# A change to a kernel

A Trainium2 kernel in Tile. Each change is traced through the code before it is run; then its result is given, and at the end why.

## The inputs

From the reference program:

~~~python
D_MODEL = 1024
BATCH = 1
SEQ = 256
DEPTH = 2
CTX_LEN = 256
GRID_W = 64
N_BRANCH = 3
BRANCH_W = D_MODEL // 2
RET_HEADS = 4
RET_DK = BRANCH_W // RET_HEADS
DIFF_HEADS = 4
DIFF_DV = BRANCH_W // DIFF_HEADS
DIFF_DQK = DIFF_DV // 2
MLP_GROUPS = 4
MLP_GW = BRANCH_W // MLP_GROUPS
CHUNK = 128
RET_CHUNK = 128
Q_BLOCK = 128
ROPE_BASE = 10000.0
EPS = 1e-6
KV_SIZES = (BRANCH_W, BRANCH_W, BRANCH_W, BRANCH_W)
REST_SIZES = (BRANCH_W,) * 7 + (N_BRANCH * D_MODEL,)
IN_SIZES = KV_SIZES + REST_SIZES
KV_COLS = 4 * BRANCH_W
IN_COLS = KV_COLS + 7 * BRANCH_W + N_BRANCH * D_MODEL
HEAD_DIM = 64
SB_HEADS = 8
FOX_HEADS = 8
DSA_HEADS = 8
DSA_KV_HEADS = 2
DSA_GROUP = DSA_HEADS // DSA_KV_HEADS
IDX_HEADS = 4
IDX_DIM = 64
BRANCH_WIDTH = SB_HEADS * HEAD_DIM
D_FF = 4 * D_MODEL
ROPE_THETA = 500000.0
ROT_DIM = HEAD_DIM // 4
TOPK_MAX = 256
NORM_EPS = 1e-6
COL_TOTAL = sum(COL_SIZES)
COL_SPLITS = tuple(sum(COL_SIZES[:i + 1]) for i in range(len(COL_SIZES) - 1))
def setup_inputs(seed=0):
    out = dict(first_inputs(seed))
    for name, value in second_inputs(seed + 1).items():
        if name != "x":
            out[name + "_2"] = value
    return out
def setup_inputs(seed=0):
    import zlib
    import numpy as np
    out = dict(_drawn_inputs(seed))
    spreads = {}
    factors = {'diff_lambda_k': 4.013, 'g_mix_2': 2.68, 'g_final_2': 2.712}
    for name, (base, spread) in spreads.items():
        noise = np.random.default_rng([zlib.crc32(name.encode()), seed]).standard_normal(out[name].shape)
        drawn = base * np.exp(spread * noise) if base else spread * noise
        out[name] = jnp.asarray(drawn.astype(out[name].dtype))
    for name, factor in factors.items():
        out[name] = (out[name] * factor).astype(out[name].dtype)
    return out
~~~

## The kernel

This version passes the check below. Parts that the changes do not touch are left out, as marked.

~~~python
import math
from collections import deque
from contextlib import ExitStack
import numpy as np
import concourse.bass as bass
import concourse.tile as tile
from concourse import mybir
from concourse._compat import with_exitstack
F32 = mybir.dt.float32
F32R = mybir.dt.float32r
I32 = mybir.dt.int32
AF = mybir.ActivationFunctionType
ALU = mybir.AluOpType
AX = mybir.AxisListType
P = 128
D = 1024
KT = D // P
DEPTH = 2
EPS = 1e-6
NEG = -1.0e30
GONE = -3.0e38
LAG0, LAGB, LAGK, LAG1, LAGU, LAGD, NTOK = 3, 5, 5, 4, 4, 4, 1
RK, RV, DK, DV, RQ, RG, DQ, DG, MU, MV, MG = range(11)
GATE_RET, GATE_MLP, GATE_DIFF = 11, 13, 15
ORDER1 = [MG, MU, MV, RK, RV, RQ, RG, DK, DV, DQ, DG]
MERGE1 = ((1, GATE_MLP), (0, GATE_RET), (2, GATE_DIFF))
KCQI, QC, QA, KA, VA, QB, KB, VB, GL = range(9)
TAIL = -1
# ... lines 29 to 34 left out
    def rope(dim):
        n = dim // 4
        inv = (np.float32(10000.0) ** (-np.arange(n, dtype=np.float32) / np.float32(n))).astype(np.float32)
        t = np.arange(256)
        row = (t // 64).astype(np.float32)
        col = (t % 64).astype(np.float32)
        ang = np.concatenate([row[:, None] * inv, col[:, None] * inv], axis=-1).astype(np.float64)
        return np.cos(ang), np.sin(ang)
# ... lines 43 to 73 left out
CONSTS, COFF = make_consts()
@with_exitstack
def two_block_kernel(ctx: ExitStack, tc: tile.TileContext, A, out):
    nc = tc.nc
    pe, dve, act, pool, sp = nc.tensor, nc.vector, nc.scalar, nc.gpsimd, nc.sync
    RSE = dve
    def wait(n):
        for _ in range(n):
            yield
    LFY = 6
    GB = 2
    GP = 2
    SLOW = [1, 5]
    cp = ctx.enter_context(tc.tile_pool(name="cp", bufs=1))
    bp = ctx.enter_context(tc.tile_pool(name="bp", bufs=24))
    kp = ctx.enter_context(tc.tile_pool(name="kp", bufs=41))
    tp = ctx.enter_context(tc.tile_pool(name="tp", bufs=2))
    mmp = ctx.enter_context(tc.tile_pool(name="mmp", bufs=4, space=bass.MemoryType.PSUM))
    smp = ctx.enter_context(tc.tile_pool(name="smp", bufs=4, space=bass.MemoryType.PSUM))
    cnt = [0]
    def nm(s):
        cnt[0] += 1
        return f"{s}_{cnt[0]}"
    def T(pool_, shape, tag, dtype=F32, bufs=None):
        kw = {} if bufs is None else {"bufs": bufs}
        return pool_.tile(shape, dtype, name=nm(tag), tag=tag, **kw)
    def t2(shape, dtype=F32):
        return T(kp, shape, "k2", dtype)
    def t4(shape, dtype=F32):
        return T(bp, shape, "k4", dtype)
    def mm_bank():
        return mmp.tile([P, 512], F32, name=nm("mm"), tag="mm")
    def sm_bank():
        return smp.tile([P, 512], F32, name=nm("sm"), tag="sm")
    cst = cp.tile([P, CONSTS.shape[1]], F32, name="cst")
    EARLY = COFF["sel"][0] + COFF["sel"][1]
    def C(name):
        o, w = COFF[name]
        return cst[:, o:o + w]
# ... lines 113 to 115 left out
        def __init__(self, gen):
            self.gen = gen
            self.done = False
        def step(self):
            try:
                next(self.gen)
            except StopIteration:
                self.done = True
        def finish(self):
            while not self.done:
                self.step()
    def spawn(gen):
        t = Task(gen)
        tasks.append(t)
        return t
    RATE = [2]
    def tick():
        for _ in range(min(RATE[0], len(tasks))):
            t = tasks.popleft()
            t.step()
            if not t.done:
                tasks.append(t)
    def serial(*gens):
        for g in gens:
            yield from g
    def after(ts):
        while any(not t.done for t in ts):
            yield
    def join(ts):
        while any(not t.done for t in ts):
            for t in ts:
                if not t.done:
                    t.step()
        for t in ts:
            if t in tasks:
                tasks.remove(t)
    units = []
    slow = set()
    def slowly():
        slow.update(range(len(units) + SLOW[0], len(units) + SLOW[1]))
# ... lines 156 to 193 left out
    def load_to(n):
        for i in range(state["dma"], min(len(units), n)):
            raws[i] = t4([P, 2, 512])
            sp.dma_start(raws[i], units[i])
            state["dma"] = i + 1
    def split_task(n, eng=dve):
        for i in range(state["split"], min(len(units), n)):
            state["split"] = i + 1
            if i in unsplit:
                continue
            r = raws.pop(i)
            h = t4([P, 2, 512], F32R)
            lo = t4([P, 2, 512], F32R)
            act.activation(h, r, AF.Copy)
            yield
            (pool if i in slow else eng).tensor_tensor(lo, r, h.bitcast(F32), op=ALU.subtract)
            splits[i] = (h, lo)
    def split_to(n, eng=dve):
        run(split_task(n, eng))
    def advance():
        load_to(state["use"] + 6)
        split_to(state["use"] + 3)
    def next_unit(ahead=True):
        if ahead:
            advance()
        w = splits.pop(state["use"])
        state["use"] += 1
        return w
    def raw_unit():
        w = raws.pop(state["use"])
        state["use"] += 1
        return w
    def mm3(ps, lh, ll, rh, rl, start, stop):
        pe.matmul(ps, lh, rh, start=start, stop=False)
        pe.matmul(ps, lh, rl, start=False, stop=False)
        pe.matmul(ps, ll, rh, start=False, stop=stop)
    def split(h, lo, src, scale=None):
        if scale is None:
            act.activation(h, src, AF.Copy)
            dve.tensor_tensor(lo, src, h.bitcast(F32), op=ALU.subtract)
        else:
            act.activation(h, src, AF.Copy, scale=scale)
            dve.scalar_tensor_tensor(lo, src, scale, h.bitcast(F32), op0=ALU.mult, op1=ALU.subtract)
    class Acts:
        def __init__(self, wide):
            self.wide, self.t = wide, {}
        def dst(self, tb, g):
            if self.wide:
                k = (tb // 2, g)
                if k not in self.t:
                    self.t[k] = (t4([P, 4, 256], F32R), t4([P, 4, 256], F32R))
                sl = slice(tb % 2 * P, (tb % 2 + 1) * P)
                return tuple(x[:, :, sl] for x in self.t[k])
            self.t[tb, g] = (t2([P, 4, P], F32R), t2([P, 4, P], F32R))
            return self.t[tb, g]
        def pair(self, s, g):
            self.dst(2 * s, g)
            return self.t[s, g]
        def stat(self, tb):
            def get(kt):
                if self.wide:
                    sl = slice(tb % 2 * P, (tb % 2 + 1) * P)
                    return tuple(x[:, kt % 4, sl] for x in self.t[tb // 2, kt // 4])
                return tuple(x[:, kt % 4] for x in self.t[tb, kt // 4])
            return get
        def mov(self, kt):
            return tuple(x[:, kt % 4] for x in self.t[0, kt // 4])
# ... lines 261 to 263 left out
        ps, w = {}, {}
# ... lines 265 to 287 left out
    def projT(nk, hT, evac, bank=mm_bank):
        ps = {}
        for u in range(nk):
            wh, wl = next_unit()
            for cb in range(4):
                if u == 0:
                    ps[cb] = bank()
                for k in range(2):
                    kt = 2 * u + k
                    s = slice(cb * P, (cb + 1) * P)
                    mm3(ps[cb][:, :256], wh[:, k, s], wl[:, k, s], *hT.mov(kt),
                        start=(kt == 0), stop=(kt == 2 * nk - 1))
                if u == nk - 1:
                    evac(cb, ps.pop(cb))
                tick()
    def rsqrt(v, n, eng=dve):
# ... lines 304 to 307 left out
        for e in (13.0 / 27.0, 4.0 / 9.0, 1.0 / 3.0):
# ... lines 309 to 317 left out
            else:
                dve.tensor_tensor(t, y, y, op=ALU.mult)
                dve.tensor_tensor(t, t, v, op=ALU.mult)
            dve.scalar_tensor_tensor(y, t, s3, y, op0=ALU.subtract, op1=ALU.mult, reverse0=True)
        return y
    def small(n, tag="small"):
        return T(tp, [P, 8], tag, bufs=12)[:, :n]
    def sum_sq(x, sq, i=0, n=1):
        for c in range(2):
            act.activation(t2([P, 512]), x[c], AF.Square, accum_out=sq[:, c * n + i:c * n + i + 1])
    def rms_scale(sq, n=1, eng=dve):
        v = small(n)
        eng.tensor_tensor(v, sq[:, 0:n], sq[:, n:2 * n], op=ALU.add)
        eng.tensor_scalar(v, v, 1.0 / D, EPS, op0=ALU.mult, op1=ALU.add)
        return rsqrt(v, n, eng)
    def transposed4(src):
        ps = sm_bank().rearrange("p (a b) -> p a b", a=4)
        for k in range(4):
            pe.transpose(ps[:, k], src[:, k * P:(k + 1) * P], ident)
        return ps
    def transposed_quarter(xn, p):
        ps = sm_bank().rearrange("p (k t) -> p k t", k=2)
        for k in range(2):
            for i in range(2):
                kt = 2 * p + k
                pe.transpose(ps[:, k, i * P:(i + 1) * P], xn[i][kt // 4][:, kt % 4 * P:(kt % 4 + 1) * P], ident)
        return ps
    def affine(hT, s, p, ps, mods, on_act, eng=dve):
        hh, hl = (x[:, 2 * (p % 2):2 * (p % 2) + 2] for x in hT.pair(s, p // 2))
        tmp = t2([P, 2, 256])
        for k in range(2):
# ... lines 349 to 354 left out
        yield
        act.activation(hh, tmp, AF.Copy)
        yield
        eng.tensor_tensor(hl, tmp, hh.bitcast(F32), op=ALU.subtract)
    def transpose_half(hT, tb, g, src, scale=None):
        ps = transposed4(src)
        yield
        split(*hT.dst(tb, g), ps, scale)
    begin = len(nc.cur_bb.bb.instructions)
    def pin():
        last = {}
        for i in nc.cur_bb.bb.instructions[begin:]:
            e = i.engine
            if e in last:
                tc.add_manual_dep(i, last[e].name, mybir.DependencyInfo(
                    mybir.DependencyClass.NoSync, mybir.DependencyReason.DATA), reason="pin")
            last[e] = i
    def run(gen):
        for _ in gen:
            pass
    def halves(src):
        x = [t2([P, 512]) for _ in range(2)]
        for c in range(2):
            sp.dma_start(x[c], src[:, c * 512:(c + 1) * 512])
        return x
    def load_x(tb):
        return halves(A["x"][tb * P:(tb + 1) * P] if tb < 2 else A["ctx"][(tb - 2) * P:(tb - 1) * P])
    cT = cp.tile([P, KT, 2], F32, name="cT")
# ... lines 383 to 386 left out
    gpre = cp.tile([P, DEPTH, KT], F32, name="gpre")
    sp.dma_start(gpre, A["g_pre"])
    bmodT = cp.tile([P, DEPTH, 24], F32, name="bmodT")
    sp.dma_start(bmodT, A["b_modT"])
    posi = cp.tile([P, 2], I32, name="posi")
    sp.dma_start(posi, A["positions"].rearrange("o (t p) -> p (o t)", p=P))
    bfb = cp.tile([P, DEPTH, 8], F32, name="bfb")
# ... lines 394 to 399 left out
    th = cp.tile([P, KT, 2], F32, name="th")
    act.activation(th, cT, AF.Tanh, scale=0.5)
    dve.tensor_scalar(th, th, 0.5, 0.5, op0=ALU.mult, op1=ALU.add)
    dve.tensor_tensor(c32[:, :, 0:2], th, cT, op=ALU.mult)
    def load_g(ap):
        return halves(ap.partition_broadcast(P))
    def update_affine(x, osb, sqo, hT, s, mods):
# ... lines 407 to 421 left out
        for p in range(0, 4, 2):
            ps = [transposed_quarter(xn, p + k) for k in range(2)]
            yield
            g = [affine(hT, s, p + k, ps[k], mods, k == 1, pool if s else dve) for k in range(2)]
            for _ in range(3):
                for x in g:
                    next(x, None)
                yield
    def norm_g(x, hT, tb, g):
        sq = small(2)
        sum_sq(x, sq)
        rs = rms_scale(sq, 1, RSE)
        for c in range(2):
            xn = t2([P, 512])
            dve.scalar_tensor_tensor(xn, x[c], rs, g[c], op0=ALU.mult, op1=ALU.mult)
            yield from transpose_half(hT, tb, c, xn)
    sel = C("sel")
    def modulation0(mods, p):
        ps = sm_bank()
# ... lines 441 to 446 left out
        rows = t2([P, 512])
        act.activation(rows, ps, AF.Copy)
        yield
        for j in range(4):
            pe.matmul(ps[:, 2 * j:2 * j + 2], rows[:, j * P:(j + 1) * P], sel, start=True, stop=True)
        src = ps[:, 0:8].rearrange("p (a k s) -> p a s k", a=2, k=2)
        b = bmodT[:, 0, 0:16].rearrange("p (a k) -> p a k", a=2)[:, :, None, 2 * p:2 * p + 2]
        shift, scale = (mods[:, :, 1 - a, 2 * p:2 * p + 2] for a in range(2))
# ... lines 455 to 457 left out
        dve.scalar_tensor_tensor(scale, scale, 1.0, g, op0=ALU.add, op1=ALU.mult)
    def mod_dots(l, b0, nb, streams, res, pause):
        sb = []
        for s in range(streams):
            x, t = t4([P, D]), t4([P, D])
            sp.dma_start(x, A["c_rows"][s].partition_broadcast(P))
            act.activation(t, x, AF.Tanh, scale=0.5)
# ... lines 465 to 468 left out
        for i in range(nb + 1):
            if i < nb:
                ws[i] = t4([P, D])
                sp.dma_start(ws[i], A["w_modT"][l, b0 + i])
            if i:
                w = ws.pop(i - 1)
                for s in range(streams):
                    o = w if s == streams - 1 else t4([P, D])
                    dve.tensor_tensor_reduce(o, w, sb[s], 0.5, 0.0, op0=ALU.mult, op1=ALU.add,
                                             accum_out=res[:, s, i - 1:i])
# ... lines 479 to 482 left out
    def modulation_task(l, mods):
        res = T(tp, [P, 2, 16], "mres", bufs=1)
        yield from mod_dots(l, 0, 16, 2, res, 5)
        for s in range(2):
            dve.tensor_copy(mods[:, s, 1], res[:, s, 0:KT])
            dve.scalar_tensor_tensor(mods[:, s, 0], res[:, s, KT:2 * KT], 1.0, gpre[:, l],
                                     op0=ALU.add, op1=ALU.mult)
    def gates_task(l, gg):
# ... lines 491 to 494 left out
        for s in range(n):
            for c in range(2):
# ... lines 497 to 502 left out
                dve.tensor_tensor(gg[s][c], pt, gpost[c], op=ALU.mult)
    h_acts = Acts(True)
    def first_group(evac):
        mods0 = T(tp, [P, 2, 2, KT], "mods")
        xn = [[None, None] for _ in range(4)]
        rs = {}
        def norms(s):
            sq = small(4)
            for i in range(2):
                sum_sq(xs0[2 * s + i], sq, i, 2)
            rs[s] = rms_scale(sq, 2)
        def scaled(tb, c, eng):
            o = xn[tb][c] = t2([P, 512])
            eng.tensor_scalar(o, xs0[tb][c], rs[tb // 2][:, tb % 2:tb % 2 + 1], None, op0=ALU.mult)
        def transposed(s, p):
            return transposed_quarter(xn[2 * s:2 * s + 2], p)
        def modulated(p, xT):
            g = [affine(h_acts, s, p, xT[s], mods0, s == 1) for s in xT]
            for _ in range(3):
                for x in g:
                    next(x, None)
        acc = [mm_bank() for _ in range(4)]
        w = {}
        def products(p, tb):
            a = h_acts.stat(tb)
            wh, wl = w[p]
            for k in range(2):
                kt = 2 * p + k
                mm3(acc[tb], *a(kt), wh[:, k], wl[:, k], start=(kt == 0), stop=(kt == KT - 1))
        norms(0)
        for tb in range(2):
            scaled(tb, 0, dve)
        for p in range(4):
# ... lines 536 to 551 left out
            if p == 0:
                split_to(5, pool)
            run(m)
            modulated(p, xT)
            if p == 0:
                w[0] = next_unit(False)
                norms(1)
                for tb in range(2, 4):
                    scaled(tb, 0, dve)
                for tb in range(4):
                    scaled(tb, 1, pool)
            split_to(5 * p + 6)
            if p < 3:
                w[p + 1] = next_unit(False)
            for tb in range(p == 1 and 3 or 2, 4 if p else 0):
                products(p - 1, tb)
        for tb in range(4):
# ... lines 569 to 572 left out
    NG = DEPTH * 8
    lgx = cp.tile([P, NG], F32, name="lgx")
    lg = cp.tile([P, NG], F32, name="lg")
    nlg = cp.tile([P, NG], F32, name="nlg")
    lq = cp.tile([P, DEPTH, 2, 64], F32, name="lq")
    lk = cp.tile([P, DEPTH, 2, 64], F32, name="lk")
    le = cp.tile([P, DEPTH, 2], F32, name="le")
    lam = cp.tile([P, DEPTH], F32, name="lam")
    nlam = cp.tile([P, DEPTH], F32, name="nlam")
    LAM_INIT = [0.8 - 0.6 * math.exp(-0.3 * l) for l in range(DEPTH)]
    wsT = cp.tile([P, DEPTH, 4, P], F32, name="wsT")
    bsT = cp.tile([P, DEPTH, 4], F32, name="bsT")
    posf = cp.tile([P, 2], F32, name="posf")
    ang = cp.tile([P, 2, 8], F32, name="ang")
    kk = cp.tile([P, 2, 8], F32, name="kk")
    rt = cp.tile([P, 2, 4, 8], F32, name="rt")
    def positions(x):
# ... lines 590 to 593 left out
        RND = 12582912.0
# ... lines 595 to 601 left out
        PI = 3.1415925
# ... lines 603 to 609 left out
    def load_consts(x):
        for t in (cst[:, EARLY:], lgx, lq[:, 0, 0], lk[:, 0, 0], wsT[:, 0, 0], bsT[:, 0]):
            dve.tensor_copy(t[:, 0:1], x[:, 0:1])
        sp.dma_start(cst[:, EARLY:], A["consts"][:, EARLY:])
        sp.dma_start(lgx, A["ret_decay"].partition_broadcast(P))
        sp.dma_start(lq, A["lam_q"].partition_broadcast(P).rearrange("p (a b c) -> p a b c", a=2, b=2))
        sp.dma_start(lk, A["lam_k"].partition_broadcast(P).rearrange("p (a b c) -> p a b c", a=2, b=2))
        sp.dma_start(wsT, A["mlp_ws"])
        sp.dma_start(bsT, A["mlp_bs"])
# ... lines 619 to 638 left out
        act.activation(e, a, AF.Exp, scale=-1.0)
# ... lines 640 to 651 left out
    def block1_layer(l, hT, xin, t_norm):
# ... lines 653 to 678 left out
        def silu2():
            st = {}
            def ev(tb, ps):
                o = t2([P, 512])
                act.activation(o, ps, AF.Tanh, scale=0.5)
                dve.scalar_tensor_tensor(o, o, 1.0, ps, op0=ALU.add, op1=ALU.mult)
                st[tb] = o
            return st, ev
        def rope(ps, tb, table, half):
# ... lines 688 to 698 left out
            dve.tensor_tensor(tv[:, :, 1], z4[:, :, 0],
                              tab[:, None, 1, :].to_broadcast([P, nh // 2, half]), op=ALU.mult)
            pool.tensor_tensor(o, o, tt, op=ALU.add)
            return o
        def copy_tile(ps, scale=None):
            o = t2([P, 512])
            if scale is None:
                act.activation(o, ps, AF.Copy)
            else:
                act.activation(o, ps, AF.Copy, scale=scale)
            return o
        ob = {}
# ... lines 711 to 719 left out
        def ev_mu(tb, ps):
            g = smg[tb]
            dve.tensor_tensor(g, ps, g, op=ALU.mult)
            ug[tb] = g
# ... lines 724 to 727 left out
        def mlp_task(tb, vn):
            yield from wait(2)
            ps = sm_bank().rearrange("p (a b) -> p a b", a=4)
            for g in range(4):
                pe.matmul(ps[:, g], wsT[:, l, g], vn[:, g * P:(g + 1) * P], start=True, stop=True)
            yield
            o = t2([P, 4, P])
            dve.tensor_tensor(o, ps, bsT[:, l, :, None].to_broadcast([P, 4, P]), op=ALU.add)
            o = o.rearrange("p a b -> p (a b)")
            pool.tensor_tensor(o, o, ug[tb], op=ALU.mult)
            ob[1, tb] = (o, 0.5)
        def ev_mv(tb, ps):
            st = T(tp, [P, 6], "bnst", bufs=4)
            dve.bn_stats(st, ps)
            mv = small(2)
            dve.bn_aggr(mv, st)
            v = small(1)
            dve.tensor_scalar(v, mv[:, 1:2], EPS, None, op0=ALU.add)
            rs = rsqrt(v, 1)
            vn = t2([P, 512])
            dve.tensor_scalar(vn, ps, mv[:, 0:1], rs, op0=ALU.subtract, op1=ALU.mult)
            t_mlp.append(spawn(mlp_task(tb, vn)))
# ... lines 750 to 754 left out
        join(([t_tab] if l == 0 else []) + t_norm)
        ktok, kT, qT, qfT, qbT, rv = {}, {}, {}, {}, {}, {}
        t_rk, t_rq, t_st = [], [], []
        def rk_task(tb, k):
            yield from wait(2)
            ps = transposed4(k)
            yield
            o = t2([P, 4, P])
            act.activation(o, ps, AF.Copy)
            kT[tb] = o
        def ev_rk(tb, ps):
            if tb < 2:
                k = rope(ps, tb, "rope_rk", 64)
            else:
                k = copy_tile(ps, scale=128 ** -0.5)
                ktok[tb] = k
            if tb < 2 or not last:
                t_rk.append(spawn(rk_task(tb, k)))
        proj(4, allt, ev_rk)
        join([t_tab])
        S = t4([P, 4, 2, P])
        vds = {}
        def ev_rv(tb, ps):
            v = copy_tile(ps)
            rv[tb] = v
            if tb >= 2:
                vd = t4([P, 4, 2, P])
                for s in range(2):
                    dve.tensor_tensor(vd[:, :, s], ps.rearrange("p (a b) -> p a b", a=4),
                                      dec[:, tb - 2, s, :, None].to_broadcast([P, 4, P]), op=ALU.mult)
                vds[tb] = vd
        proj(4, allt, ev_rv)
        def state_task():
            for hh in range(2):
                ps = sm_bank().rearrange("p (a s b) -> p a s b", a=2, s=2)
                for h2 in range(2):
                    h = 2 * hh + h2
                    for jb in range(2):
                        pe.matmul(ps[:, h2], ktok[2 + jb][:, h * P:(h + 1) * P], vds[2 + jb][:, h],
                                  start=(jb == 0), stop=(jb == 1))
                yield
                act.activation(S[:, 2 * hh:2 * hh + 2], ps, AF.Copy)
        t_st.append(spawn(state_task()))
        def rq_task(tb, q):
# ... lines 799 to 801 left out
            o = t2([P, 4, P])
            act.activation(o, ps, AF.Copy)
            qT[tb] = o
            if tb < 2:
                for s, dst in ((0, qfT), (1, qbT)):
                    o2 = t2([P, 4, P])
                    for h in range(4):
# ... lines 809 to 812 left out
        def ev_rq(tb, ps):
            q = rope(ps, tb, "rope_rq", 64) if tb < 2 else copy_tile(ps)
            t_rq.append(spawn(rq_task(tb, q)))
# ... lines 816 to 819 left out
        def ret_task(tb):
# ... lines 821 to 825 left out
            for h2 in range(2):
                ps = sm_bank().rearrange("p (a j b) -> p a j b", a=2, j=2)
                for a in range(2):
                    for jb in range(2):
                        pe.matmul(ps[:, a, jb], kT[s0 + jb][:, 2 * h2 + a], qT[tb][:, 2 * h2 + a],
                                  start=True, stop=True)
                yield
                sd = t2([P, 2, 2, P])
# ... lines 834 to 837 left out
                for a in range(2):
# ... lines 839 to 843 left out
                    if tb < 2:
                        pe.matmul(pos, qfT[tb][:, h], S[:, h, 0], start=False, stop=False)
                        pe.matmul(pos, qbT[tb][:, h], S[:, h, 1], start=False, stop=True)
                yield
                act.activation(o1[:, 2 * h2:2 * h2 + 2], po[:, 0:256].rearrange("p (a b) -> p a b", a=2), AF.Copy)
                for a in range(2):
                    jk = T(tp, [P, P], "jk", bufs=2)
# ... lines 851 to 861 left out
        t_ret = [spawn(serial(*[ret_task(tb) for tb in t])) for t in (((2, 0), (3, 1)) if not last else ((0,), (1,)))]
        kdT = [(t4([P, 2, 512], F32R), t4([P, 2, 512], F32R)) for _ in range(2)]
        def key_slice(tb):
            kb = (tb + 2) % 4
            return slice(kb * P, (kb + 1) * P)
        t_dk = []
        def dk_task(tb, k):
            yield from wait(2)
            ps = transposed4(k)
            yield
            for i in range(2):
                kh, kl = (x[:, :, key_slice(tb)] for x in kdT[i])
                split(kh, kl, ps[:, 2 * i:2 * i + 2])
        def ev_dk(tb, ps):
            k = rope(ps, tb, "rope_dd", 32) if tb < 2 else copy_tile(ps)
            t_dk.append(spawn(dk_task(tb, k)))
        proj(4, allt, ev_dk)
        dv = {}
        def ev_dv(tb, ps):
            dv[tb] = copy_tile(ps)
        proj(4, allt, ev_dv)
        dq = {}
        def ev_dq(tb, ps):
            dq[tb] = rope(ps, tb, "rope_dd", 32) if tb < 2 else copy_tile(ps)
# ... lines 886 to 888 left out
        def diff_task(tb):
            nkb = 4 if tb < 2 else 2
            nk = nkb * P
            yield from after(t_dk)
            qh, ql = t2([P, 4, P], F32R), t2([P, 4, P], F32R)
            ps = transposed4(dq[tb])
            yield
            split(qh, ql, ps)
            yield
            r0s = small(4)
            for h in range(4):
                ex = []
                st = small(8)
                ps = [sm_bank()[:, :nk] for _ in range(2)]
                kh, kl = (x[:, h % 2, :nk] for x in kdT[h // 2])
                for i, (a, b) in enumerate(((qh, kh), (qh, kl), (ql, kh))):
                    for m in range(2):
                        r = slice(64 * m, 64 * m + 64)
                        pe.matmul(ps[m], a[r, h], b[r], start=(i == 0), stop=(i == 2))
                yield
# ... lines 909 to 926 left out
                aT = t2([P, 512])
                act.activation(aT[:, :nk], pt[:, :nk], AF.Copy)
                yield
                po = sm_bank()
# ... lines 931 to 951 left out
        y = {}
        yT = Acts(False)
        waits = {0: t_ret, 1: t_mlp, 2: t_diff}
        gg = [[None, None] for _ in range(ntb // 2)]
        for bi, (b, _) in enumerate(MERGE1):
            if bi == GB:
                t_gate = spawn(gates_task(l, gg))
            def oT(tb):
                o, scale = ob.pop((b, tb))
                ps = transposed4(o)
                yield
                oh = t2([P, 4, P], F32R)
                ol = t2([P, 4, P], F32R)
                split(oh, ol, ps, scale)
                ob[b, tb] = (oh, ol)
            merge(b, bi, full, waits[b], oT, lambda tb: ob.pop((b, tb)), y, yT if bi == 2 else None)
# ... lines 968 to 971 left out
        new = {tb: load_x(tb) if l == 0 else xin[tb] for tb in range(ntb)}
        nxt = Acts(True)
        later = []
        def ev_out(c, tb, ps):
# ... lines 976 to 1002 left out
    def merge(b, bi, full, waits, oT, operands, y, yT):
        for c in range(2):
            gt = {}
            def ev_gate(tb, ps):
                t = t2([P, 512])
                act.activation(t, ps, AF.Tanh, scale=0.5)
                gt[tb] = t
# ... lines 1010 to 1019 left out
            def ev_o(tb, ps):
                t = gt.pop(tb)
                dve.scalar_tensor_tensor(t, t, 1.0, ps, op0=ALU.add, op1=ALU.mult)
                if bi == 0:
                    y[tb, c] = t
                    return
                ys = y[tb, c]
                if yT is None:
                    pool.tensor_tensor(ys, ys, t, op=ALU.add)
                else:
                    dve.tensor_tensor(ys, ys, t, op=ALU.add)
                    run(transpose_half(yT, tb, c, y.pop((tb, c)), scale=0.5))
            proj(2, acts, ev_o)
    h_acts, xb, t_norm = block1_layer(0, h_acts, None, [])
    h_acts, xb, _ = block1_layer(1, h_acts, xb, t_norm)
    xb = [xb[0], xb[1]]
    SHE, SLE = pool, pool
    tri = cp.tile([P, 2, P], F32R, name="tri")
    dve.tensor_copy(tri[:, 0], C("negge"))
    dve.tensor_copy(tri[:, 1], C("negone"))
    pairs = cp.tile([P, 4, P], F32R, name="pairs")
    dve.tensor_copy(pairs, C("pair")[:, :, None].to_broadcast([P, 4, P]))
    def prope(z, nh, tb):
        ta = T(tp, [P, 8, 16], "pr_a", bufs=2)[:, :nh]
        tb_ = T(tp, [P, 8, 16], "pr_b", bufs=2)[:, :nh]
        cs = rt[:, tb, None, 0:2, :].rearrange("p o a f -> p o (a f)").to_broadcast([P, nh, 16])
        dve.tensor_tensor(ta, z[:, :, 0:16], cs, op=ALU.mult)
        dve.tensor_tensor(tb_[:, :, 0:8], z[:, :, 8:16], rt[:, tb, None, 2, :].to_broadcast([P, nh, 8]), op=ALU.mult)
        dve.tensor_tensor(tb_[:, :, 8:16], z[:, :, 0:8], rt[:, tb, None, 3, :].to_broadcast([P, nh, 8]), op=ALU.mult)
        dve.tensor_tensor(z[:, :, 0:16], ta, tb_, op=ALU.add)
    def attend(tb, pair, scores, bias, v, pT):
        S_ = P * (tb + 1)
        ps = sm_bank()[:, :2 * S_].rearrange("p (j s) -> p j s", j=2)
        scores(ps, tb, pair, S_)
        yield
        z = t2([P, 2, 256])[:, :, :S_]
        st = small(8)
        for j in range(2):
            dve.tensor_tensor_reduce(z[:, j], ps[:, j], bias(tb, 2 * pair + j), 1.0, -3.0e38,
                                     op0=ALU.add, op1=ALU.max, accum_out=st[:, j:j + 1])
        dve.tensor_scalar(st[:, 2:4], st[:, 0:2], -1.0, None, op0=ALU.mult)
        yield
        for j in range(2):
            act.activation(z[:, j], z[:, j], AF.Exp, bias=st[:, 2 + j:3 + j], accum_out=st[:, 4 + j:5 + j])
        yield
        dve.reciprocal(st[:, 6:8], st[:, 4:6])
        for j in range(2):
            dve.tensor_scalar(z[:, j], z[:, j], st[:, 6 + j:7 + j], None, op0=ALU.mult)
        yield
        pt = sm_bank()[:, :2 * S_].rearrange("p (j s) -> p j s", j=2)
        for j in range(2):
            for sb in range(tb + 1):
                pe.transpose(pt[:, j, sb * P:(sb + 1) * P], z[:, j, sb * P:(sb + 1) * P], ident)
        yield
        for j in range(2):
            o = pT[j][:, 0:P] if tb == 0 else pT[j][:, P:3 * P]
            (act.copy if j else dve.tensor_copy)(o, pt[:, j])
    def attend_out(pair, pT, vcols, dst):
        po = sm_bank()[:, :256]
        for j in range(2):
            o = po[j * 64:(j + 1) * 64]
            pe.matmul(o, vcols(0, 2 * pair + j), pT[j][:, 0:256], start=True, stop=False)
            pe.matmul(o[:, P:256], vcols(1, 2 * pair + j), pT[j][:, 256:384], start=False, stop=True)
        yield
        split(dst[pair // 2][0][:, pair % 2], dst[pair // 2][1][:, pair % 2], po)
    def block2_layer(l, hT):
        acts = {tb: hT.stat(tb) for tb in range(2)}
        brT = {}
        def branch(b):
            brT[b] = [(t2([P, 2, 256], F32R), t2([P, 2, 256], F32R)) for _ in range(2)]
        def zeros():
            t = t2([P, 2, 256])
            pool.memset(t, 0.0)
            return t
        kiD = zeros()
        kbdC = [zeros() for _ in range(2)]
        qiT = t2([P, 2, 256])
        vc = {}
        t_c = []
        def kcqi_task(tb, z):
            prope(z.rearrange("p (n f) -> p n f", f=64)[:, 0:6], 6, tb)
            k2 = t2([P, 2, 2, 64])
            dve.tensor_copy(k2, z[:, 0:P].rearrange("p (g f) -> p g f", g=2)[:, :, None, :].to_broadcast([P, 2, 2, 64]))
            yield
            pt = sm_bank().rearrange("p (a b) -> p a b", a=4)
            for g_ in range(2):
                pe.transpose(pt[:, g_], k2[:, g_].rearrange("p a b -> p (a b)"), ident)
                pe.transpose(pt[:, 2 + g_], z[:, (1 + g_) * P:(2 + g_) * P], ident)
            yield
            sl = slice(tb * P, (tb + 1) * P)
            for g_ in range(2):
                act.activation(kbdC[g_][0:64, 0, sl], pt[0:64, g_], AF.Copy)
                dve.tensor_copy(kbdC[g_][64:128, 1, sl], pt[64:128, g_])
            act.activation(qiT[:, :, sl], pt[:, 2:4], AF.Copy)
        def ev_kcqi(tb, ps):
            z = t2([P, 512])
            act.activation(z, ps, AF.Copy)
            vc[tb] = z[:, 384:512]
            t_c.append(spawn(kcqi_task(tb, z)))
        proj(4, acts, ev_kcqi, lag={1: LAGK})
        qcT = [t2([P, 2, 256]) for _ in range(2)]
        def qc_task(tb, z):
            prope(z.rearrange("p (n f) -> p n f", f=64), 8, tb)
            yield
            pt = sm_bank().rearrange("p (a b) -> p a b", a=4)
            for p_ in range(4):
                pe.transpose(pt[:, p_], z[:, p_ * P:(p_ + 1) * P], ident)
            yield
            for i in range(2):
                act.activation(qcT[i][:, :, tb * P:(tb + 1) * P], pt[:, 2 * i:2 * i + 2], AF.Copy)
        def ev_qc(tb, ps):
            z = t2([P, 512])
            act.activation(z, ps, AF.Copy, scale=0.125)
            t_c.append(spawn(qc_task(tb, z)))
        proj(4, acts, ev_qc)
        wh, wl = next_unit()
        ps = mm_bank()[:, :256]
        whv = wh.rearrange("p a (k c) -> p (a k) c", c=P)
        wlv = wl.rearrange("p a (k c) -> p (a k) c", c=P)
        for kt in range(KT):
            mm3(ps, whv[:, kt], wlv[:, kt], *hT.mov(kt), start=(kt == 0), stop=(kt == KT - 1))
        tailT = t2([P, 256])
        act.activation(tailT, ps, AF.Copy)
        tail = {}
        lfx = T(tp, [P, 2, 8], "lfx")
# ... lines 1145 to 1148 left out
        def ki_task():
            for tb in range(2):
# ... lines 1151 to 1153 left out
                t = T(tp, [P, P], "tail")
                act.activation(t, pt[:, :P], AF.Copy)
                tail[tb] = t
                dve.tensor_tensor(lfx[:, tb], t[:, 64:72], bfb[:, l], op=ALU.add)
# ... lines 1158 to 1163 left out
                yield
                sl = slice(tb * P, (tb + 1) * P)
                act.activation(kiD[0:64, 0, sl], pt[0:64, :P], AF.Copy)
                dve.tensor_copy(kiD[64:128, 1, sl], pt[64:128, :P])
        t_ki = spawn(ki_task())
        def lf_task():
# ... lines 1170 to 1172 left out
            lf2 = T(tp, [P, 2, 40], "lf2")
            pool.memset(lf2, 0.0)
            for k in range(2):
                dve.tensor_copy(lf2[:, :, 32 * k:32 * k + 8], lf)
# ... lines 1177 to 1179 left out
            ps = sm_bank()[0:40, 0:256]
            pe.matmul(ps, lf2[:, 0], nlo, start=True, stop=False)
            pe.matmul(ps[:, P:], lf2[:, 1], nlo[:, :P], start=False, stop=True)
            yield
            par = C("par")
            for k in range(2):
                act.activation(cs[0:40, k], ps, AF.Copy, scale=par[0:40, k:k + 1])
            for k in range(2):
                dve.scalar_tensor_tensor(cs[32:40, k], ps[32:40], par[32:40, k:k + 1], cs[32:40, k].bitcast(F32),
                                         op0=ALU.mult, op1=ALU.subtract)
        t_lf = spawn(lf_task())
        Ms = [t2([P, P]), t2([P, 256])]
        def dsa_task():
            yield from after(t_c + [t_ki])
            for tb in range(2):
                S_ = P * (tb + 1)
                wv = small(4)
                dve.tensor_scalar(wv, tail[tb][:, 96:100], 0.5, None, op0=ALU.mult)
                scv = t2([P, 256])[:, :S_]
                for p_ in range(2):
                    ps = sm_bank()[:, :2 * S_].rearrange("p (j s) -> p j s", j=2)
                    pe.matmul(ps, qiT[:, p_, tb * P:(tb + 1) * P], kiD[:, :, :S_], start=True, stop=True)
                    yield
                    r = t2([P, 2, 256])[:, :, :S_]
                    act.activation(r, ps, AF.Relu, scale=0.125)
                    for j in range(2):
                        i = 2 * p_ + j
                        if i == 0:
                            dve.tensor_scalar(scv, r[:, j], wv[:, 0:1], None, op0=ALU.mult)
                        else:
                            dve.scalar_tensor_tensor(scv, r[:, j], wv[:, i:i + 1], scv, op0=ALU.mult, op1=ALU.add)
                    yield
                dve.tensor_tensor(scv[:, tb * P:], scv[:, tb * P:], causal, op=ALU.add)
                m8 = small(8)
                for it in range(8):
                    dve.max(m8, scv)
                    dve.match_replace(scv, m8, scv, GONE)
                    yield
                M = Ms[tb]
                dve.tensor_scalar(M, scv, -2.0e38, -NEG, op0=ALU.is_lt, op1=ALU.mult)
                dve.tensor_scalar(M, M, NEG, None, op0=ALU.add)
                dve.tensor_tensor(M[:, tb * P:], M[:, tb * P:], causal, op=ALU.add)
                yield
            def scores(ps, tb, pair, S_):
                pe.matmul(ps, qcT[pair // 2][:, pair % 2, tb * P:(tb + 1) * P], kbdC[pair // 2][:, :, :S_], start=True, stop=True)
            branch(2)
            for pair in range(4):
                pT = [t2([P, 384]) for _ in range(2)]
                for tb in range(2):
                    yield from attend(tb, pair, scores, lambda tb_, h: Ms[tb_], None, pT)
                yield
                yield from attend_out(pair, pT, lambda sb, h: vc[sb][:, (h // 4) * 64:(h // 4 + 1) * 64], brT[2])
        t_dsa = spawn(dsa_task())
        qbT = [t2([P, 2, 256]) for _ in range(2)]
        kbdB = [zeros() for _ in range(4)]
        def ev_qb(cb, ps):
            act.activation(qbT[cb // 2][:, cb % 2], ps[:, :256], AF.Copy, scale=0.125)
        projT(4, hT, ev_qb)
        def ev_kb(cb, ps):
            act.activation(kbdB[cb][0:64, 0], ps[0:64, :256], AF.Copy)
            dve.tensor_copy(kbdB[cb][64:128, 1], ps[64:128, :256])
        projT(4, hT, ev_kb)
        vb = {}
        def ev_vb(tb, ps):
            vb[tb] = t2([P, 512])
            act.activation(vb[tb], ps, AF.Copy)
        proj(4, acts, ev_vb)
        def fox_task():
            yield from after([t_lf])
            def scores(ps, tb, pair, S_):
                pe.matmul(ps, qbT[pair // 2][:, pair % 2, tb * P:(tb + 1) * P], kbdB[pair][:, :, :S_], start=True, stop=False)
                pe.matmul(ps, pairs[0:40, pair], cs[0:40, :, :S_], start=False, stop=True)
            branch(1)
            for pair in range(4):
                pT = [t2([P, 384]) for _ in range(2)]
                for tb in range(2):
                    yield from attend(tb, pair, scores, lambda tb_, h: causal2 if tb_ else causal, None, pT)
                yield
                yield from attend_out(pair, pT, lambda sb, h: vb[sb][:, h * 64:(h + 1) * 64], brT[1])
        t_fox = spawn(fox_task())
        qbdA = [zeros() for _ in range(4)]
        def ev_qa(cb, ps):
            act.activation(qbdA[cb][0:64, 0], ps[0:64, :256], AF.Copy, scale=0.125)
            dve.tensor_scalar(qbdA[cb][64:128, 1], ps[64:128, :256], 0.125, None, op0=ALU.mult)
        projT(4, hT, ev_qa)
        kaT = [t2([P, 2, 256]) for _ in range(2)]
        def ev_ka(cb, ps):
            act.activation(kaT[cb // 2][:, cb % 2], ps[:, :256], AF.Copy)
        projT(4, hT, ev_ka)
        va = {}
        def ev_va(tb, ps):
            va[tb] = t2([P, 512])
            act.activation(va[tb], ps, AF.Copy)
        proj(4, acts, ev_va)
        def sb_task():
            zs, ss = [], []
            for i in range(6):
                ps = sm_bank()
                if i < 4:
                    pe.matmul(ps, kaT[i // 2][:, i % 2, 0:P], qbdA[i], start=True, stop=True)
                else:
                    for a in range(2):
                        p_ = 2 * (i - 4) + a
                        pe.matmul(ps[:, a * 256:(a + 1) * 256], kaT[p_ // 2][:, p_ % 2, P:256], qbdA[p_][:, :, P:256],
                                  start=True, stop=True)
                yield
                z = t2([P, 512])
                s = t2([P, 512])
                act.activation(s, ps, AF.Abs)
                dve.tensor_copy(z, ps)
                zs.append(z)
                ss.append(s)
                yield
            for i in range(6):
                act.activation(ss[i], ss[i], AF.Exp, scale=-1.0)
                if i % 2:
                    yield
            for i in range(6):
                act.activation(ss[i], ss[i], AF.Ln, bias=1.0)
                dve.scalar_tensor_tensor(ss[i], zs[i], 0.0, ss[i], op0=ALU.max, op1=ALU.add)
                def diag(t):
                    if i < 4:
                        return t.rearrange("p (a b) -> p a b", a=2)[:, :, 0:P], 2
                    return t.rearrange("p (a b) -> p a b", a=4), 4
                d, n = diag(ss[i])
                dve.tensor_tensor(d, d, C("lt")[:, None, :].to_broadcast([P, n, P]), op=ALU.mult)
                d, n = diag(zs[i])
                pool.tensor_tensor(d, d, C("ltneg")[:, None, :].to_broadcast([P, n, P]), op=ALU.add)
                if i % 2:
                    yield
# ... lines 1310 to 1316 left out
            for i in (4, 5, 0, 1, 2, 3):
                ps = sm_bank()
                pe.matmul(ps, tri[:, 0], sh[i], start=True, stop=False)
                pe.matmul(ps, tri[:, 0], sl[i], start=False, stop=(i >= 4))
                if i < 4:
                    half = slice(2 * (i % 2), 2 * (i % 2) + 2)
                    for k, s1 in enumerate((sh[4 + i // 2], sl[4 + i // 2])):
                        pe.matmul(ps.rearrange("p (a b) -> p a b", a=2)[:, :, P:], tri[:, 1],
                                  s1.rearrange("p (a b) -> p a b", a=4)[:, half], start=False, stop=(k == 1))
                yield
                dve.tensor_tensor(zs[i], ps, zs[i], op=ALU.add)
# ... lines 1328 to 1330 left out
            for p_ in range(4):
# ... lines 1332 to 1334 left out
                for j in range(2):
                    h = 2 * p_ + j
                    o = po[j * 64:(j + 1) * 64]
                    pe.matmul(o, va[0][:, h * 64:(h + 1) * 64], w0[:, j], start=True, stop=False)
                    pe.matmul(o[:, P:256], va[1][:, h * 64:(h + 1) * 64], w1[:, j], start=False, stop=True)
                yield
                split(brT[0][p_ // 2][0][:, p_ % 2], brT[0][p_ // 2][1][:, p_ % 2], po)
        t_sb = spawn(sb_task())
        y = {}
        yT = Acts(False)
        waits = {0: [t_sb], 1: [t_fox], 2: [t_dsa]}
        for bi, b in enumerate(MERGE2):
            def operands(tb):
                sl = slice(tb * P, (tb + 1) * P)
                class Pair:
                    def __init__(self, i):
                        self.i = i
                    def __getitem__(self, k):
                        kt = k[1]
                        return brT[b][kt // 2][self.i][:, kt % 2, sl]
                return Pair(0), Pair(1)
            merge(b, bi, acts, waits[b], None, operands, y, yT if bi == 2 else None)
        ya = {tb: yT.stat(tb) for tb in range(2)}
        g = load_g(A["g_mlp_2"][l])
        h2 = Acts(True)
        def ev_out(c, tb, ps):
            xs = xb[tb][c]
            dve.tensor_tensor(xs, ps, xs, op=ALU.add)
            if c == 1:
                run(norm_g(xb[tb], h2, tb, g))
        proj(4, ya, ev_out, groups=2, lag={1: LAG1})
        acc = {}
        def up(f):
            uT = Acts(f >= NTOK)
            if f < NTOK:
                def ev(tb, ps):
                    r = t2([P, 512])
                    act.activation(r, ps, AF.Relu)
                    dve.tensor_tensor(r, r, r, op=ALU.mult)
                    run(transpose_half(uT, tb, 0, r))
                proj(4, {tb: h2.stat(tb) for tb in range(2)}, ev, lag={1: LAGU})
            else:
                uT.dst(0, 0)
                uh, ul = uT.t[0, 0]
                def ev(cb, ps):
                    r = t2([P, 256])
                    act.activation(r, ps[:, :256], AF.Relu)
                    dve.tensor_tensor(r, r, r, op=ALU.mult)
                    split(uh[:, cb], ul[:, cb], r)
                projT(4, h2, ev, sm_bank)
            return uT
        def down(f, uT, lag):
            w = {}
            for step in range(4 + lag):
                if step < 4:
                    w[step] = next_unit()
                for tb in range(2):
# ... lines 1392 to 1398 left out
                    for k in range(2):
                        kt = 2 * k2 + k
                        uh, ul = uT.stat(tb)(kt)
                        mm3(acc[tb, c], uh, ul, wh[:, k], wl[:, k],
                            start=(f == 0 and kt == 0), stop=(f == 7 and kt == 3))
                    if f == 7 and k2 == 1:
                        xs = xb[tb][c]
                        dve.tensor_tensor(xs, acc[tb, c], xs, op=ALU.add)
                        if c == 1:
                            end(tb)
        nxt = Acts(True)
        last = l == DEPTH - 1
        g_end = load_g(A["g_final_2"] if last else A["g_mix_2"][l + 1])
        def end(tb):
            if not last:
                run(norm_g(xb[tb], nxt, tb, g_end))
                return
            sq = small(2)
            sum_sq(xb[tb], sq)
            rs = rms_scale(sq)
            for c in range(2):
                o = t2([P, 512])
                dve.scalar_tensor_tensor(o, xb[tb][c], rs, g_end[c], op0=ALU.mult, op1=ALU.mult)
                sp.dma_start(out[0, tb * P:(tb + 1) * P, c * 512:(c + 1) * 512], o)
# ... lines 1423 to 1430 left out
def layout(inputs):
    f = lambda n: np.asarray(inputs[n])
    a = {}
    def tiles(w):
        *lead, K, N = w.shape
        n = len(lead)
        w = w.reshape(*lead, K // 256, 2, P, N // 512, 512)
        return w.transpose(*range(n), n + 3, n, n + 2, n + 1, n + 4)
# ... lines 1439 to 1467 left out
    a["w_in_2"] = tiles(np.concatenate(
        [cols[n] for n in ("kc", "qi", "vc", "qc", "qa", "ka", "va", "qb", "kb", "vb", "gl")], -1))
    zero = lambda n: np.zeros((DEPTH, D, n), w.dtype)
    tail = np.concatenate([cols["ki"], cols["fl"], zero(24), cols["wi"], zero(28)], -1)
    a["w_tail"] = tail.reshape(DEPTH, KT, P, P).transpose(0, 2, 1, 3).reshape(DEPTH, P, 2, 512)
# ... lines 1473 to 1480 left out
def kernel(**inputs):
    import concourse.bacc as bacc
    from concourse.bass_utils import run_bass_kernel_spmd
    host = layout(inputs)
    nc = bacc.Bacc("TRN2", target_bir_lowering=False, num_devices=1)
    A = {k: nc.dram_tensor("in_" + k, v.shape, mybir.dt.from_np(v.dtype), kind="ExternalInput").ap()
         for k, v in host.items()}
    out = nc.dram_tensor("out", (1, 256, D), F32, kind="ExternalOutput").ap()
    with tile.TileContext(nc) as tc:
        two_block_kernel(tc, A, out)
    r = run_bass_kernel_spmd(nc, [{"in_" + k: v for k, v in host.items()}], core_ids=[0])
    return r.results[0]["out"]
~~~

## The check

Each version is built for the chip and then run in the instruction-level simulator with its race detector on. The run must end, and the outputs must be finite and agree with the reference within bounds. A version can fail by a data race, a semaphore race, a deadlock, NaN or inf, wrong values, a read of memory that it has not written, or a refusal by the build. The simulator fills memory that was never written with NaN and refuses most reads of bytes that still belong to an earlier tile. Tile gives a tile its slot at its first write; tiles of one tag take their slots in the order in which the code first writes them, while other ready work may be reordered; a deadlock over slots is found when the kernel is built. The race detector takes semaphore waits and drains, with what follows from them, as order. Queue order serves between TensorE's matmuls and transposes, except in the row-tile case below; on another engine it does not order a compute instruction's write after an earlier compute instruction's read, whatever the distance. It also counts as data races, when nothing orders them, two engines on one PSUM bank and 32-partition quadrant, reads included; two matmuls from different row tiles of one tiling mode into one bank and quadrant; and two Pool instructions in which different Q7 cores both read or both write the same 16 partitions, the cores being counted from each operand's start partition. A wait on an engine's compute instruction covers its earlier compute instructions. Most reads of SBUF or PSUM bytes last written under another tensor's name are refused, padding included.

## Change 1, to the kernel above

~~~diff
--- before.py
+++ after.py
@@ -1091,6 +1091,10 @@
             t = t2([P, 2, 256])
             pool.memset(t, 0.0)
             return t
+        def zeros4():
+            t = t4([P, 2, 2, 256], F32R)
+            pool.memset(t.bitcast(F32), 0.0)
+            return t
         kiD = zeros()
         kbdC = [zeros() for _ in range(2)]
         qiT = t2([P, 2, 256])
@@ -1230,14 +1234,17 @@
                 yield
                 yield from attend_out(pair, pT, lambda sb, h: vc[sb][:, (h // 4) * 64:(h // 4 + 1) * 64], brT[2])
         t_dsa = spawn(dsa_task())
-        qbT = [t2([P, 2, 256]) for _ in range(2)]
-        kbdB = [zeros() for _ in range(4)]
+        qbT = [(t2([P, 2, 256], F32R), t2([P, 2, 256], F32R)) for _ in range(2)]
+        kbdB = [(zeros4(), zeros4()) for _ in range(2)]
         def ev_qb(cb, ps):
-            act.activation(qbT[cb // 2][:, cb % 2], ps[:, :256], AF.Copy, scale=0.125)
+            h, lo = (t[:, cb % 2] for t in qbT[cb // 2])
+            split(h, lo, ps[:, :256], scale=0.125)
         projT(4, hT, ev_qb)
         def ev_kb(cb, ps):
-            act.activation(kbdB[cb][0:64, 0], ps[0:64, :256], AF.Copy)
-            dve.tensor_copy(kbdB[cb][64:128, 1], ps[64:128, :256])
+            h, lo = (t[:, cb % 2] for t in kbdB[cb // 2])
+            for j in range(2):
+                r = slice(64 * j, 64 * j + 64)
+                split(h[r, j], lo[r, j], ps[r, :256])
         projT(4, hT, ev_kb)
         vb = {}
         def ev_vb(tb, ps):
@@ -1247,7 +1254,9 @@
         def fox_task():
             yield from after([t_lf])
             def scores(ps, tb, pair, S_):
-                pe.matmul(ps, qbT[pair // 2][:, pair % 2, tb * P:(tb + 1) * P], kbdB[pair][:, :, :S_], start=True, stop=False)
+                qh, ql = (t[:, pair % 2, tb * P:(tb + 1) * P] for t in qbT[pair // 2])
+                kh, kl = (t[:, pair % 2, :, :S_] for t in kbdB[pair // 2])
+                mm3(ps, qh, ql, kh, kl, start=True, stop=False)
                 pe.matmul(ps, pairs[0:40, pair], cs[0:40, :, :S_], start=False, stop=True)
             branch(1)
             for pair in range(4):
~~~

### Trace

**Step 1. The hunks.**
- Hunk 1 adds `zeros4()`: a `[P, 2, 2, 256]` F32R tile from `bp`, tag `k4`, cleared by a Pool memset through an F32 view.
- Hunk 2a: `qbT` goes from two `k2` F32 tiles to two (high, low) pairs of `k2` F32R tiles. `kbdB` goes from four `k2` zero tiles to two pairs of `zeros4()` tiles.
- Hunk 2b: `ev_qb` and `ev_kb` use `split` in place of copies. They read PSUM from `mm` banks on ACT and then DVE.
- Hunk 3: fox `scores` takes views of the pairs and issues `mm3` (three F32R matmuls) in place of one F32 matmul. The `pairs`/`cs` matmul stays.

**Step 2. `zeros4`: size and legality.** One partition holds 2·2·256·4 = 4096 bytes. The `k4` tag already holds `[P, 2, 512]` F32 at 4096 bytes, so the slot size does not grow and `bp` stays at 24 slots. `t.bitcast(F32)` on a tile is the form in `h.bitcast(F32)`; both dtypes are 4 bytes, so the view keeps its shape. Pool writes SBUF here, which the engine may do. Does the F32R matmul later see bytes that an F32 write left? Those bytes are zero, which is the same value in either format. Whether the builder demands that every writer of an F32R operand carry that dtype is not shown by any line, and the Trainium skill does not say; this remains a residual risk.

**Step 3. Slots of `k2`.** Before the change, code order writes four zero tiles before `projT(4, hT, ev_qb)` and two `qbT` tiles within it: six live as fox starts. After it, none is written at the memsets, and four are written in `ev_qb` (cb 0 writes the first pair, cb 2 the second). At each code point the count is at most the old one: 0 against 4, then 4 against 6. `split` allocates nothing. The 41 slots see less pressure.

**Step 4. Slots of `k4`.** Can four more long-lived tiles starve the weight stream? In block 2, `hT` with two token blocks takes keys (0,0) and (0,1), two tiles each: 4. With the four new tiles that is up to 8 held outside the weight stream, from the memsets to the end of `t_fox`.

Weights: `advance` loads to use+6 and splits to use+3, so the ahead part is three raws and three pairs, nine tiles, with one more raw during a split. Units held inside `proj` are additional, and its body is partly left out, so the total cannot be formed directly.

A comparison with block 1 bounds it. From `ev_dk` to the `t_diff` merge, `hT` holds four token blocks: keys (0,0), (0,1), (1,0), (1,1), eight tiles. `kdT` adds four, live because `diff_task` reads it. That is at least 12 beside the same stream, through `proj(4, allt, ...)` without a lag argument and through `merge`. That code fits 24 slots, so the stream there needs at most 12.

Block 2 during the new lifetime runs `projT` (each unit consumed as it is taken), `proj(4, acts, ...)` without a lag argument for `vb` and `va`, and the same `merge`. That makes 8 beside the stream, below 12. The calls with explicit lag, `lag={1: LAGK}`, `lag={1: LAG1}` and `lag={1: LAGU}`, lie outside: the first precedes the memsets, and the others follow the three merges, whose waits include `[t_fox]`. `h2`, four more wide tiles, is also written only after the merges.

**Step 5. A cycle through the Pool queue?** Under a pinned order, a memset that waits for a slot holds later Pool work. `pin()` keeps in code order only the instructions it chains, and the slots the memset waits for belong to tiles whose readers come earlier in code, such as the `qc` and tail weights. Those readers do not depend on Pool work coded later. The wait therefore ends.

**Step 6. `ev_qb`.** Take cb = 0: `h, lo = (t[:, cb % 2] for t in qbT[cb // 2])` gives two `[128, 256]` views. `split` with a scale issues `act.activation(h, src, AF.Copy, scale=scale)` and then the `scalar_tensor_tensor` that writes src·0.125 − h to `lo`. cb = 1 fills index 1, cb = 2 and 3 the second pair; every byte is written. DVE has one PSUM input and one SBUF input, within the Trainium skill's PSUM page limit of one PSUM tensor. Its read of `ps` follows ACT's through the dependency on `h`.

**Step 7. `ev_kb`.** For cb = 3, `kbdB[1]` index 1 is used. With j = 0, r = 0:64 the high part goes to `h[0:64, 0]`; with j = 1, r = 64:128 it goes to `h[64:128, 1]`. `lo` takes the same places. All operands start at partition 0 or at 64 together. Shapes are `[64, 256]` on each side.

Can ACT's read for j = 1 collide with DVE's read for j = 0? They touch quadrants 2–3 and 0–1 of one bank, and the PSUM skill page confines a collision to one bank and quadrant. Within one half, DVE waits for ACT's `h`.

The unwritten halves, `h[64:128, 0]` and `h[0:64, 1]`, keep the memset zeros in both tiles. The memset writes the same tile first, so the write order is a tracked dependency. No cell stays NaN.

**Step 8. Fox `scores`.** Pair 0, tb 0: S_ = 128, `qh` is `[128, 128]`, `kh` is `[128, 2, 128]`, and output `ps` is `[128, 2, 128]`, 256 columns. Pair 3, tb 1: `qbT[1]` index 1, columns 128:256, `kh` `[128, 2, 256]`, 512 columns, one full bank. The pair index matches cb in the writers.

`mm3(..., start=True, stop=False)` starts only on its first matmul and stops on none; the `pairs` matmul adds with `stop=True`. One clear of the bits covers all four, over identical columns. TensorE runs them in program order. No other group shares this `sm` bank.

**Step 9. Readiness.** `t_fox` is spawned after `projT` for qb and kb and `proj` for vb, so every `qbT` and `kbdB` write is coded before a `scores` call. Lifetime ends with pair 3. The names are not rebound later in `block2_layer`: `qbdA` and `kaT` are others. The generator expressions read `pair` and `tb` and are unpacked at once.

**Step 10. Values.** The products are qh·kh + qh·kl + ql·kh; only low·low is dropped, the same precision form `mm3` gives every projection. The scale 0.125 enters once, in q. The zero blocks keep head 0 and head 1 apart: column block 0 sums only partitions 0:64. The result matches the former scores closely.

**Step 11. Weighing.** No certain fault arises. The riskiest new access is the F32R read of the `kbdB` regions that only the Pool memset wrote; `pool.memset(t.bitcast(F32), 0.0)`, on the same tile and before the splits, closes it for content. The remaining doubts are the four extra `k4` tiles, bounded by block 1's larger hold, and an unseen builder rule on F32R writers. The forecast is that the version passes.

Verdict before the run: it passes the check (chance of passing: 77 in 100).

### Result

The version passed the check.

## Why change 1 passed

A near version was refused by the build:

~~~text
AssertionError: memset: ap has dtype dt.float32r, which MEMSET cannot write (the compiler back end fails NEFF generation with NCC_IXCG864, an ISA check); memset a float32 bitcast of the access pattern instead, ap.bitcast(dt.float32), which fills it with the constant's float32 bits (a float32r matmul truncates the low 12 mantissa bits of whatever the tile holds)
  line 1499, in kernel: two_block_kernel(tc, A, out)
  line 1439, in two_block_kernel: h_acts = block2_layer(l, h_acts)
  line 1238, in block2_layer: kbdB = [(zeros4(), zeros4()) for _ in range(2)]
  line 1096, in zeros4: pool.memset(t, 0.0)
~~~

From that version to this one:

~~~diff
--- before.py
+++ after.py
@@ -1094,5 +1094,5 @@
         def zeros4():
             t = t4([P, 2, 2, 256], F32R)
-            pool.memset(t, 0.0)
+            pool.memset(t.bitcast(F32), 0.0)
             return t
         kiD = zeros()
~~~

The riskiest place is the clear of the new F32R tiles: `t = t4([P, 2, 2, 256], F32R)` followed by `pool.memset(t.bitcast(F32), 0.0)`. The rule that decides it comes from the message: MEMSET cannot write float32r, and, as the message puts it, one can memset a float32 bitcast of the access pattern instead. The near version differs only in `pool.memset(t, 0.0)`, and the build refused it at that line, inside `kbdB = [(zeros4(), zeros4()) for _ in range(2)]`. With the bitcast the instruction is legal, and the bytes are the same tile's.

The message adds that a float32r matmul truncates the low 12 mantissa bits of whatever the tile holds. Zero loses nothing by this.

The clear is needed. `ev_kb` writes only `h[r, j]` and `lo[r, j]` with `r = slice(64 * j, 64 * j + 64)`, so half of each tile keeps its zeros, and the fox matmuls read all 128 partitions. The kernel's older `zeros()` used a plain F32 tile, where the question never arose.

The rest holds by the code. `mm3(ps, qh, ql, kh, kl, start=True, stop=False)` opens one group, and the `pairs` matmul closes it. Both `split` calls per block write matching halves in the same partitions.

On a chip. No chip run of this version is shown, and a pass in the simulator leaves that open.

The trace in hindsight. Steps 2 and 11 decided it: both picked out the bitcast memset, and step 11 ranked the zeros it leaves as the riskiest read. Step 2 justified the bitcast by a form already in the kernel, by size and shape, and by the bits of zero; that MEMSET refuses float32r was missed. Its doubt, whether an F32R matmul operand may be written through an F32 view, is settled by the pass for this memset only. Step 4's counts hold on recount (8 held tiles against at least 12 of 24), but the stream's share rests on `proj`, partly left out; the pass shows that the slots suffice. Step 5 names `pin()`, whose call is not printed.

To carry over. When a tile changes to float32r, check every instruction that fills it, memset included, for whether it may write that dtype; a zero fill goes through a float32 bitcast of the same tile.
